# A change to a kernel

A Trainium2 kernel in raw Bass. Each change is traced through the code before it is run; then its result is given, and at the end why.

## The inputs

From the reference program:

~~~python
D_MODEL = 1024
BATCH = 1
SEQ = 512
DEPTH = 1
CHUNK = 64
Q_BLOCK = 128
SB_HEADS = 8
SB_HD = 64
SB_DIM = SB_HEADS * SB_HD
ML_HEADS = 4
ML_HD = 128
ML_DIM = ML_HEADS * ML_HD
CONV_W = 4
MEM_LEN = 256
MEM_HEADS = 4
MEM_HD = 128
MEM_DIM = MEM_HEADS * MEM_HD
N_BRANCH = 3
N_KEYS = 128
N_EXPERTS = N_KEYS * N_KEYS
PEER_HEADS = 8
PEER_QDIM = 256
PEER_HALF = PEER_QDIM // 2
PEER_TOPK = 16
PEER_BLOCK = 128
EPS = 1e-6
IN_COLS = 3 * SB_DIM + 3 * ML_DIM + 2 * ML_HEADS + ML_DIM + MEM_DIM + N_BRANCH * D_MODEL
kernel_name = "hybrid_stickbreak_mlstm_memxattn_peer"
_drawn_inputs = setup_inputs
def setup_inputs(seed: int = 0) -> dict:
    key = jax.random.key(seed)
    ks = jax.random.split(key, 26)
    def nrm(k, shape, scale):
        return jax.random.normal(k, shape, jnp.float32) * scale
    L = DEPTH
    return {
        "x": nrm(ks[0], (BATCH, SEQ, D_MODEL), 1.0),
        "mem": nrm(ks[1], (BATCH, MEM_LEN, D_MODEL), 1.0),
        "g_mix": 1.0 + nrm(ks[2], (L, D_MODEL), 0.1),
        "w_in": nrm(ks[3], (L, D_MODEL, IN_COLS), D_MODEL ** -0.5),
        "b_igate": nrm(ks[4], (L, ML_HEADS), 0.1),
        "b_fgate": 3.0 + nrm(ks[5], (L, ML_HEADS), 0.5),
        "conv_w": nrm(ks[6], (L, CONV_W, 2 * ML_DIM), 0.5),
        "conv_b": nrm(ks[7], (L, 2 * ML_DIM), 0.02),
        "ml_norm_g": 1.0 + nrm(ks[8], (L, ML_HD), 0.1),
        "mem_norm_g": 1.0 + nrm(ks[9], (L, D_MODEL), 0.1),
        "w_mem_kv": nrm(ks[10], (L, D_MODEL, 2 * MEM_DIM), D_MODEL ** -0.5),
        "q_norm_g": 1.0 + nrm(ks[11], (L, MEM_HD), 0.1),
        "k_norm_g": 1.0 + nrm(ks[12], (L, MEM_HD), 0.1),
        "w_sb_o": nrm(ks[13], (L, SB_DIM, D_MODEL), SB_DIM ** -0.5),
        "w_ml_o": nrm(ks[14], (L, ML_DIM, D_MODEL), ML_DIM ** -0.5),
        "w_mem_o": nrm(ks[15], (L, MEM_DIM, D_MODEL), MEM_DIM ** -0.5),
        "b_gate": nrm(ks[16], (L, N_BRANCH * D_MODEL), 0.1),
        "w_out": nrm(ks[17], (L, D_MODEL, D_MODEL), D_MODEL ** -0.5),
        "g_ffn": 1.0 + nrm(ks[18], (L, D_MODEL), 0.1),
        "w_peer_q": nrm(ks[19], (L, D_MODEL, PEER_HEADS * PEER_QDIM), D_MODEL ** -0.5),
        "peer_k1": nrm(ks[20], (L, PEER_HEADS, N_KEYS, PEER_HALF), PEER_HALF ** -0.5),
        "peer_k2": nrm(ks[21], (L, PEER_HEADS, N_KEYS, PEER_HALF), PEER_HALF ** -0.5),
        "peer_u": nrm(ks[22], (L, N_EXPERTS, D_MODEL), D_MODEL ** -0.5),
        "peer_v": nrm(ks[23], (L, N_EXPERTS, D_MODEL), 0.5),
    }
def setup_inputs(seed=0):
    import zlib
    import numpy as np
    out = dict(_drawn_inputs(seed))
    spreads = {}
    factors = {'b_igate': 64.0, 'conv_b': 3.348, 'q_norm_g': 3.16, 'k_norm_g': 3.259}
    for name, (base, spread) in spreads.items():
        noise = np.random.default_rng([zlib.crc32(name.encode()), seed]).standard_normal(out[name].shape)
        drawn = base * np.exp(spread * noise) if base else spread * noise
        out[name] = __import__('jax').numpy.asarray(drawn.astype(out[name].dtype))
    for name, factor in factors.items():
        out[name] = (out[name] * factor).astype(out[name].dtype)
    return out
~~~

## The kernel

This version passes the check below. Parts that the changes do not touch are left out, as marked.

~~~python
from contextlib import ExitStack
import concourse.bass as bass
import numpy as np
from concourse import mybir
F32 = mybir.dt.float32
F32R = mybir.dt.float32r
BF16 = mybir.dt.bfloat16
U32 = mybir.dt.uint32
ALU = mybir.AluOpType
ACT = mybir.ActivationFunctionType
AX = mybir.AxisListType
P = 128
T = 512
TT = T // P
D = 1024
KD = D // P
MEM = 256
MT = MEM // P
SBH, SBD = 8, 64
MLH = 4
NH = 4
HD = 128
BANK = 512
CAUSAL_AT = [0, 512, 1024, 896]
# ... lines 25 to 29 left out
NKEYS = 128
NEG = -3.0e38
GT = 8
PAIR = 2
# ... lines 34 to 40 stand in the diff
N_GATE = N_TOP + PER_BLOCK * (NBLK // 4)
PAIRS = SBH // 2
MASKED = -1.0e30
EARLY = (N_GATE + 8, N_GATE + 12, N_GATE + 16)
SPREAD = 128.0
KEEP = 1.0 - 1.0 / SPREAD
I_T, I_IF, I_N, I_KV, I_G, I_BR, I_OUT, I_PQ = 0, 16, 17, 33, 41, 65, 77, 85
# ... lines 48 to 54 left out
DVE_LOW = (0, I_IF + 1) + tuple(I_KV + d for d in (1, 2, 4, 5, 7, 8, 10, 11)) + (I_PQ - 1,)
# ... lines 56 to 58 left out
def weights_of(n):
    if n in KV_AT:
        n = I_KV + KV_AT.index(n)
    elif I_KV <= n < I_G + GATES_IN_KV:
# ... lines 63 to 68 stand in the diff
    if isinstance(value, int) and value <= 0:
        return
    eng.wait_ge(sem, value)
def build(nc, A, out, gates_dram, pre_dram, acts_dram):
    ctx = ExitStack()
    with ctx:
        def sb(name, cols, dt=F32, rows=P):
            return ctx.enter_context(nc.sbuf_tensor(name, [rows, cols], dt))
        def sem(name):
            return ctx.enter_context(nc.semaphore(name))
        ident = sb("ident", P)
# ... lines 80 to 82 left out
        eps_col = sb("eps_col", 1)
        cols = sb("cols", NCOLS)
        qg_scaled = sb("qg_scaled", 1)
        bif = sb("bif", 2, rows=4)
        sums = sb("sums", 64)
        roots = sb("roots", 64)
        rstd = sb("rstd", 64)
# ... lines 90 to 93 left out
        def carve(name, at, size, dt=F32):
            assert at + size <= STORE, (name, at + size)
            with ExitStack() as held:
                if at:
                    held.enter_context(nc.sbuf_tensor("before_" + name, [P, at], F32))
                place[name] = held.enter_context(nc.sbuf_tensor(name, [P, size], dt))
            return place[name][:, :]
# ... lines 101 to 126 left out
        rstd_b = carve("rstd_b", 51344, T)
# ... lines 128 to 141 left out
        gate_s = carve("gate_s", 45072, 4096)
        merged_r = carve_r("merged_r", 30720, 8192)
        h_res = carve("h_res", 0, 4096)
        hT_r = carve_r("hT_r", 38912, 8192)
# ... lines 146 to 152 stand in the diff
        u_raw = [carve(f"uraw{s}", at, 1024) for s, at in enumerate((12288, 13312, 22528, 23552))]
        u_pairs = [carve_r(f"u_r{s}", at, 2048) for s, at in enumerate((24576, 10240, 18432, 20480))]
        act_stage = carve("act_stage", 8192, 2048)
        qryT = carve("qryT", 26624, 2048)
# ... lines 157 to 166 left out
        onehots = [carve(f"onehots{i}", at, n * 512) for i, (at, n) in enumerate(((27648, 13), (47104, 6), (14336, 6)))]
# ... lines 168 to 182 left out
        h3 = h_res.rearrange("p (t d) -> p t d", d=D)
# ... lines 184 to 214 left out
        r_abs, r_f, r_lf, r_b, r_a, r_max, r_m, r_zero = (row(n) for n in range(8))
        r_all3 = r_all.rearrange("p (h t) -> p h t", t=T)
        S_X, S_Q, S_K, S_ML, S_H = 0, 6, 22, 30, 46
# ... lines 218 to 236 left out
        vr = vraw.rearrange("p (s c) -> p s c", c=D)
# ... lines 238 to 249 left out
        iota3 = iota_exp.bitcast(BF16).rearrange("p (k t) -> p k t", t=PAIR)
        ps = ctx.enter_context(nc.psum_tensor("ps", [P, 8 * BANK], F32))
        def bank(b, n=1):
            return ps[:, b * BANK:(b + n) * BANK]
# ... lines 254 to 260 stand in the diff
        mem_in = sem("mem_in")
        squared, rooted, scaled = sem("squared"), sem("rooted"), sem("scaled")
        turned, xT_hi, xT_out, memT_hi, memT_out = (
            sem("turned"), sem("xT_hi"), sem("xT_out"), sem("memT_hi"), sem("memT_out"))
        act_step, dve_step = sem("act_step"), sem("dve_step")
        w_in = [sem(f"w_in{s}") for s in range(4)]
# ... lines 267 to 273 stand in the diff
        pre_back = [sem(f"pre_back{s}") for s in range(4)]
        y_hi, y_lo, m_hi, m_lo = sem("y_hi"), sem("y_lo"), sem("m_hi"), sem("m_lo")
        if_ln = sem("if_ln")
        rows_made, thr_made, cols_turned, cols_out = sem("rows_made"), sem("thr_made"), sem("cols_turned"), sem("cols_out")
# ... lines 278 to 292 left out
        h_rooted, h_widened, hn_made, hT_done, hT_hi, hT_out = (
            sem("h_rooted"), sem("h_widened"), sem("hn_made"), sem("hT_done"), sem("hT_hi"), sem("hT_out"))
# ... lines 295 to 324 left out
        def _(pool):
            pool.memset(ident[:, :], 0.0).then_inc(const_set, 1)
            pool.memset(neg_tri[:, :], -1.0).then_inc(const_set, 1)
            pool.memset(neg_ones[:, :], -1.0).then_inc(const_set, 1)
            pool.memset(eps_col[:, :], EPS).then_inc(const_set, 1)
# ... lines 330 to 373 left out
            for i, done in ((0, if_low), (32, w_lo_ready)):
                pool.tensor_tensor(hi_k[:, :, 64 + i:64 + i + MLH], raw_k[:, :, i:i + MLH],
                                   hi_k[:, :, i:i + MLH].bitcast(F32), ALU.subtract).then_inc(done, 1)
# ... lines 377 to 383 left out
            low_ws(I_G + 18, I_PQ - 1 - I_G - 18)
            low_ws(I_PQ, ITEMS - I_PQ)
# ... lines 386 to 393 left out
        def _(sp):
            def load_x(i):
                sp.dma_start(xs3[:, i, :], A["x"][i * P:(i + 1) * P, :]).then_inc(x_in[i], 16)
            def load_item(n, s, skip=0, made_by_dve=1):
                wait_low_w(sp, n - 4, made_by_dve)
                w = weights_of(n) if isinstance(n, int) else n + skip
# ... lines 400 to 409 stand in the diff
                load_item(s, s)
            sp.dma_start(mems3, A["mem"].rearrange("(t p) d -> p t d", p=P)).then_inc(mem_in, 16)
            sp.dma_start(wf_raw.rearrange("p (k c) -> p k c", c=MLH),
                         A["w"][I_IF + 1].rearrange("p (k c) -> p k c", c=P)[:, :, 0:MLH]).then_inc(if_in, 16)
            sp.wait_ge(w_pool, 2)
            for n in range(4, 6):
                load_item(n, n % 4)
            sp.wait_ge(rstd_made, 1)
            sp.dma_start(acts_dram[1, 0, :].rearrange("(p t) -> p t", p=P), rstd[:, 0:TT]).then_inc(row_out, 16)
            sp.wait_ge(row_out, 16)
            sp.dma_start(rstd_p, acts_dram[1, 0, :].partition_broadcast(P)).then_inc(row_in, 16)
            for n in range(6, 8):
                load_item(n, n % 4)
            with sp.Fori(2, I_IF // 4) as i:
                for s in range(4):
                    load_item(i * 4 + s, s)
# ... lines 426 to 431 left out
            sp.dma_start(acts_dram[0, 0:4, :], r_max).then_inc(row_out, 16)
            loaded = I_KV - 1
            for m in range(24):
# ... lines 435 to 437 left out
                if m == 1:
                    sp.wait_ge(row_out, 32)
                    sp.dma_start(r_all, acts_dram[0, 0:4, :].rearrange("h t -> (h t)").partition_broadcast(P)
                                 ).then_inc(row_in, 16)
# ... lines 442 to 452 left out
            sp.dma_start(xa3, A["x"].rearrange("(t p) d -> p t d", p=P)).then_inc(xa_in, 16)
            for p in range(4, 12):
                load_item(I_BR + p, (I_BR + p) % 4)
                load_pre(p)
            def load_items(first, last, made_by_dve):
                with sp.Fori((first - I_OUT) // 4, (last - I_OUT) // 4) as i:
                    for s in range(4):
                        load_item(i * 4 + (I_OUT + s), (I_OUT + s) % 4, 1, made_by_dve)
            load_items(I_OUT, I_PQ, MIX_LOW)
            for n in range(I_PQ, I_PQ + 4):
# ... lines 463 to 475 stand in the diff
                    wait_low_u(sp, n - 4)
                sp.dma_start(u_raw[s], A["u"][n]).then_inc(u_in[s], 16)
            def load_v(n, s):
                at_least(sp, v_lo, n - 3)
                sp.dma_start(vr[:, s, :], A["v"][n]).then_inc(v_in[s], 16)
# ... lines 481 to 488 left out
            def load_act(n, s):
                at_least(sp, w_full, n - 3)
                sp.dma_start(ai3[:, s, :], acts_dram[n]).then_inc(act_back[s], 16)
            sp.wait_ge(item_done, I_OUT)
            for n in range(2):
                load_u(n, n)
            sp.wait_ge(hT_done, KD)
            for n in range(2, 4):
                load_u(n, n)
            def spill(n, s):
                sp.wait_ge(gelu_done, n + 1)
                sp.dma_start(acts_dram[n], as3[:, s, :]).then_inc(act_stored[s], 16)
# ... lines 501 to 551 left out
            for t in range(TT - 1):
                sp.wait_ge(flushed, t + 1)
                sp.dma_start(out[t * P:(t + 1) * P, :], h3[:, t, :]).then_inc(stored, 16)
            for h in range(2):
                c_ = slice(h * BANK, (h + 1) * BANK)
                sp.wait_ge(flushed, TT + h)
                sp.dma_start(out[(TT - 1) * P:TT * P, c_], h3[:, TT - 1, c_]).then_inc(stored, 16)
            sp.wait_ge(stored, 16 * (TT + 1))
        @block.tensor
        def _(pe):
            def turn(dst, src, rows_=P):
                return pe.transpose(dst, src, ident[0:rows_, 0:rows_])
            def take_item(n, made_by_dve=1):
                wait_low_w(pe, n, made_by_dve)
            def first_item(n, act, high, low, turn_last):
# ... lines 567 to 587 left out
                ins.then_inc(item_done, 1)
            def t_item(n, s, b, act, made_by_dve=1):
                take_item(n, made_by_dve)
                for k in range(KD):
                    for ww, wa in PARTS:
                        ins = pe.matmul(bank(b), wr4[:, s, ww, k * P:(k + 1) * P], act[:, wa, k, :],
                                        start=k == 0 and ww + wa == 0, stop=k == KD - 1 and ww == 1)
                ins.then_inc(item_done, 1)
            def n_item(n, s, j, b0, act, tiles, landed=None):
                take_item(n)
                for k in range(2):
                    if landed is not None:
                        pe.wait_ge(landed, (2 * j + k) // 2 + 1)
                    for t in range(tiles):
                        for ww, wa in PARTS:
                            ins = pe.matmul(bank(b0 + t), act[:, wa, 2 * j + k, t * P:(t + 1) * P],
                                            wr4[:, s, ww, k * BANK:(k + 1) * BANK],
                                            start=j == 0 and k == 0 and ww + wa == 0,
                                            stop=j == 3 and k == 1 and ww == 1, skip_group_check=True)
# ... lines 607 to 616 stand in the diff
                    ins.then_inc(turned, 1)
            def last_x():
# ... lines 619 to 626 stand in the diff
            first_item(0, xr4, xT_hi, xT_out, last_x)
            for n in range(1, 4):
                t_item(n, n % 2, n, xr4)
            pe.wait_ge(scaled, MT)
            for k in range(KD):
                for i in range(MT):
                    ins = turn(bank(4 + k // 2)[:, (k % 2 * MT + i) * P:(k % 2 * MT + i + 1) * P],
# ... lines 634 to 642 left out
            for k in range(KD):
# ... lines 644 to 646 left out
            ins.then_inc(item_done, 1)
            for b in range(4):
                if b == 0:
                    pe.wait_ge(memT_out, KD)
# ... lines 651 to 674 left out
            def turn_rows():
                pe.wait_ge(thr_made, 1)
                pe.wait_ge(y_out, PAIRS - 1)
                for i, r in enumerate((r_a, r_m)):
                    for t in range(TT):
                        at = (i * TT + t) * 4
                        ins = turn(bank(6)[:, at:at + 4], r[:, t * P:(t + 1) * P], 4)
                ins.then_inc(cols_turned, 1)
            def causal(s, kt, q0=None):
                q0 = kt if q0 is None else q0
                at = s * 3 * BANK + CAUSAL_AT[kt] + (q0 - kt) * P
# ... lines 686 to 743 left out
            def ml_values(h):
                pe.wait_ge(w_ready, h + 1)
                for t in range(TT):
                    at = (h % 2 * 3 + t // 2) * BANK + (t % 2) * (HD + 1)
# ... lines 748 to 759 left out
            pe.wait_ge(num_out, MLH)
# ... lines 761 to 771 left out
            def mem_scores(h):
                at_least(pe, mexp_ready, h - 1)
                for t in range(TT):
                    at = (h % 2) * 2 * BANK + t * MEM
# ... lines 776 to 808 left out
            def branch(b):
                pe.wait_ge(y_lo, b + 1)
                for i in range(4):
                    n, b0 = I_BR + i, 2 * i
                    take_item(b * 4 + n, MIX_LOW)
                    if isinstance(b, int) and b == 0:
                        pe.wait_ge(*((mlT_out, 2), (mlT_out, MLH), (mpT_out, NH), (my_out, NH))[i])
                    else:
                        pe.wait_ge(br_used, b * 8 + (2 * i - 6))
                    for e in range(2):
                        for k in range(4):
                            for ww, wa in PARTS:
                                at = (wa * 4 + k) * T
# ... lines 822 to 824 left out
                    ins.then_inc(item_done, 1)
# ... lines 826 to 834 left out
            def turn_second(t):
                pe.wait_ge(h_out, TT + t + 1)
                for k in range(4, KD):
                    turn_block(t, k)
            for b in range(2):
                pe.wait_ge(br_used, 20 + 4 * b)
                for j in range(4):
# ... lines 842 to 844 left out
                    if n == I_OUT + 4:
                        pe.wait_ge(h_out, TT)
# ... lines 847 to 864 left out
            out_part(2, 3).then_inc(item_done, 1)
# ... lines 866 to 869 left out
            out_part(3, 3).then_inc(item_done, 1)
# ... lines 871 to 873 left out
            pe.wait_ge(w_hi_ready, I_PQ)
# ... lines 875 to 890 left out
            ins.then_inc(item_done, 1)
# ... lines 892 to 897 left out
                                    start=True, stop=True)
                ins.then_inc(score_done, 1)
            for n in range(4):
                if n:
# ... lines 902 to 907 stand in the diff
                pe.wait_ge(pq_out, n - 3)
                t_item(I_PQ + n, (I_PQ + n) % 2, n % 4, hr4)
                for g in SCORES_AFTER.get(n, ()):
                    key_scores(g, g % 4)
            key_scores(15, 3)
            def turn_lists(t):
                pe.wait_ge(list_ready, t + 1)
                at_least(pe, list_out, t)
                for n in range(3):
                    ins = turn(bank(2)[:, n * P:(n + 1) * P], lists[t % 2].out[:, n, :])
# ... lines 918 to 943 left out
            pe.wait_ge(x2_made, KD)
# ... lines 945 to 948 left out
            def gate_group(g, s):
                pe.wait_ge(oh_ready, g + 1)
                at_least(pe, gate_out, g if s % 4 == 0 else g - 2)
                for q in range(GT):
                    for w in range(2):
                        at = (2 + 2 * (s % 4 % 3)) * BANK + q * P
# ... lines 955 to 996 left out
        def _(act):
            steps = [0]
            def link(ins):
                steps[0] += 1
                ins.then_inc(act_step, 1)
                act.wait_ge(act_step, steps[0])
# ... lines 1003 to 1008 left out
            for dst, src in ((tri_r, neg_tri[:, :]), (ones_r, neg_ones[:, :]), (ident_bf, ident[:, :]), (mask_bf, mask)):
                act.activation(dst, src, ACT.Copy).then_inc(sb_consts, 1)
# ... lines 1011 to 1015 left out
            def mem_norm():
# ... lines 1017 to 1019 left out
                act.activation(roots[:, TT:S_Q], sums[:, TT:S_Q], ACT.Sqrt, bias=eps_col[:, :],
                               scale=1.0 / D).then_inc(rooted, 1)
            def high_w(n, q):
                act.wait_ge(w_in[q], (n // 4 + 1) * 16 if isinstance(n, int) else n * 4 + (16 - 4 * q))
                at_least(act, item_done, n - 1)
                act.activation(wr4[:, q % 2, 0, :], raw3[:, q, :], ACT.Copy).then_inc(w_hi_ready, 1)
            act.wait_ge(w_half, 16)
            act.activation(wr4[:, 0, 0, 0:D // 2], raw3[:, 0, 0:D // 2], ACT.Copy).then_inc(w_hi_ready, 1)
            act.wait_ge(params_in, 16)
            for k in range(KD):
                act.wait_ge(turned, k + 1)
                act.activation(xr4[:, 0, k, :], block_bank(k), ACT.Copy,
                               scale=cols[:, C_MIX + k:C_MIX + k + 1]).then_inc(xT_hi, 1)
            square_x(3)
            act.wait_ge(squared, 1)
            act.activation(roots[:, 0:TT], sums[:, 0:TT], ACT.Sqrt, bias=eps_col[:, :], scale=1.0 / D).then_inc(rooted, 1)
# ... lines 1036 to 1039 left out
            def project(i, last=False):
                for s in range(4):
                    if last and s == 2:
                        act.wait_ge(if_in, 32)
                        act.wait_ge(w_in[I_IF % 4], (I_IF // 4 + 1) * 16)
                        link(act.activation(raw3[:, I_IF % 4, :].rearrange("p (k c) -> p k c", c=P)[:, :, 32:32 + MLH],
                                            wf_raw.rearrange("p (k c) -> p k c", c=MLH), ACT.Copy))
                    high_w(i * 4 + (s + 2), (s + 2) % 4)
            with act.Fori(1, I_IF // 4 - 1) as i:
# ... lines 1049 to 1057 stand in the diff
            high_w(I_N + 2, (I_N + 2) % 4)
            act.activation(r_abs, r_abs, ACT.Ln, bias=1.0).then_inc(if_ln, 1)
            for b in range(4):
                for j in range(4):
                    n = I_N + 4 * b + j + 2
                    if n > I_N + 2:
# ... lines 1064 to 1071 left out
            act.activation(roots[:, S_Q:S_ML], sums[:, S_Q:S_ML], ACT.Sqrt, bias=eps_col[:, :],
                           scale=1.0 / HD).then_inc(qk_rooted, 1)
# ... lines 1074 to 1077 left out
            def ln_pair(p):
# ... lines 1079 to 1084 left out
                for h in range(2):
                    act.wait_ge(act_step, steps[0] - 1 + h)
                    act.activation(lk[h], lk[h], ACT.Ln, bias=1.0).then_inc(ln_ready, 1)
            def hi_part(h):
                act.wait_ge(*((keep_ready, h + 1) if h < 2 else (keep_summed, h - 1)))
                act.activation(lkr[0][h % 2], lk[h % 2], ACT.Copy).then_inc(keep_hi, 1)
# ... lines 1091 to 1098 left out
            for p in range(PAIRS):
# ... lines 1100 to 1107 left out
                if p == 0:
                    act.wait_ge(rows_made, 1)
                    act.activation(r_m, r_m, ACT.Exp, scale=-1.0).then_inc(thr_made, 1)
            for h in range(MLH):
                act.wait_ge(d_ready, h + 1)
                act.activation(ew[h], ew[h], ACT.Exp, scale=-1.0).then_inc(e_ready, 1)
# ... lines 1114 to 1117 left out
            act.activation(roots[:, S_ML:S_H], sums[:, S_ML:S_H], ACT.Sqrt, bias=eps_col[:, :],
                           scale=1.0 / HD).then_inc(ml_rooted, 1)
            high_ws(I_G + 22)
            act.wait_ge(qk_normed, 1)
            for h in range(NH):
                act.wait_ge(qkT_done, h + 1)
                act.activation(mem_qT3[:, h, :], bank(h), ACT.Copy, scale=qg_scaled[:, 0:1]).then_inc(qkT_out, 1)
            act.wait_ge(qkT_done, NH + 1)
            act.activation(mem_kT, bank(4, 2), ACT.Copy, scale=cols[:, C_KG:C_KG + 1]).then_inc(qkT_out, 1)
            act.wait_ge(y_out, PAIRS)
            act.activation(y_r[:, 0:2048], y_sbT, ACT.Copy).then_inc(y_hi, 1)
            high_ws(I_G + 23)
            def mem_exp(h):
                act.wait_ge(mmax_ready, h + 1)
                at_least(act, mpT_done, h - 1)
                for t in range(TT):
                    at = (h % 2) * 2 * BANK + t * MEM
                    d = 8 + (h % 2) * 4 + t
                    ins = act.activation(probs[h % 2][:, t * MEM:(t + 1) * MEM], ps[:, at:at + MEM], ACT.Exp,
                                         bias=den[:, (h % 2) * 4 + t:(h % 2) * 4 + t + 1], accum_out=den[:, d:d + 1])
# ... lines 1138 to 1141 left out
            for h in range(NH):
                act.wait_ge(mpT_done, h + 1)
                at_least(act, my_done, h - 1)
                act.activation(probsT[:, h % 2, :, :], bank(4, 2).rearrange("p (m t) -> p m t", t=T),
                               ACT.Copy).then_inc(mpT_out, 1)
# ... lines 1147 to 1150 left out
            for h in range(MLH):
                act.wait_ge(mlT_done, h + 1)
                act.activation(yT[1][:, h, :], bank(h), ACT.Copy, scale=cols[:, C_MLG:C_MLG + 1]).then_inc(mlT_out, 1)
            act.wait_ge(mlT_out, MLH)
            act.activation(y_r[:, 4096:6144], y_mlT, ACT.Copy).then_inc(y_hi, 1)
            act.wait_ge(my_out, NH)
            act.wait_ge(y_lo, 2)
            act.activation(y_r[:, 8192:10240], y_memT, ACT.Copy).then_inc(y_hi, 1)
# ... lines 1159 to 1165 left out
            def merged_hi(q):
                act.wait_ge(gated, 10 + 2 * q)
                act.activation(merged_r[:, q * D:(q + 1) * D], mergedT[:, q * D:(q + 1) * D], ACT.Copy).then_inc(m_hi, 1)
# ... lines 1169 to 1177 left out
            def square_h(b, t):
                c_ = S_H + 4 * (1 - b) + t
                act.wait_ge(h_out, b * TT + t + 1)
                return act.activation(junk[:, 0:BANK], h3[:, t, b * BANK:(b + 1) * BANK], ACT.Square,
                                      accum_out=sums[:, c_:c_ + 1])
            def high_h(k):
                act.wait_ge(hT_done, k + 1)
                act.activation(hr4[:, 0, k, :], bank(k if k < 4 else k - 3), ACT.Copy,
                               scale=cols[:, C_FFN + k:C_FFN + k + 1]).then_inc(hT_hi, 1)
            for n in range(I_OUT + 2, I_PQ):
                high_w(n, n % 4)
                if n == I_OUT + 5:
                    for t in range(TT):
                        link(square_h(0, t))
                if n == I_OUT + 6:
                    for k in range(4):
# ... lines 1194 to 1205 stand in the diff
                act.wait_ge(h_widened, k + 1)
                act.activation(hn3[:, k, :], hw3[:, k % 4, :], ACT.Copy, scale=1.0 / SPREAD).then_inc(hn_made, 1)
            def score_copy(g, s):
                act.wait_ge(score_done, g + 1)
                at_least(act, score_used, g - 1)
                act.activation(sc3[:, s % 2, :], bank(4 + s % 2), ACT.Copy).then_inc(score_out, 1)
            def high_u(n, s):
                act.wait_ge(u_in[s], (n - s) * 4 + 16 if isinstance(n, int) else n * 4 + (16 - 4 * s))
                at_least(act, u_done, n - 3)
                act.activation(u2[s][:, 0, :], u_raw[s], ACT.Copy, scale=KEEP).then_inc(u_hi, 1)
            def query(n):
                act.wait_ge(item_done, I_PQ + n + 1)
                at_least(act, score_done, n - 3)
                act.activation(qryT3[:, n % 4, :], bank(n % 4), ACT.Copy).then_inc(pq_out, 1)
                if n < 14:
                    high_w(I_PQ + n + 2, (I_PQ + n + 2) % 4)
                if n == 14:
# ... lines 1223 to 1231 stand in the diff
                    act.wait_ge(act_stored[s], (n - s) * 4 if isinstance(n, int) else n * 4 - 4 * s)
                act.activation(as3[:, s, :], bank(s % 2), ACT.Gelu).then_inc(gelu_done, 1)
            for n in range(16):
                query(n)
            act.wait_ge(item_done, ITEMS)
            high_u(1, 1)
            score_copy(15, 15)
            def gate_exp(t):
                act.wait_ge(cand_top, t + 1)
                act.activation(lists[t % 2].gate, lists[t % 2].gate, ACT.Exp,
                               scale=rstd[:, S_H + t:S_H + t + 1]).then_inc(cand_exp, 1)
# ... lines 1243 to 1249 left out
            def gate_copy(g, i):
                act.wait_ge(gate_done, g + 1)
                act.activation(stage4[:, i // 4 % 2, :, (i % 4) * GT:(i % 4 + 1) * GT],
                               bank(2 + 2 * (i % 4 % 3), 2).rearrange("p (q k) -> p k q", k=NKEYS),
                               ACT.Copy).then_inc(gate_out, 1)
# ... lines 1255 to 1272 left out
            def prepare(n, s):
                act.wait_ge(v_in[s], (n - s) * 4 + 16 if isinstance(n, int) else n * 4 + (16 - 4 * s))
                at_least(act, down_done, n - 3)
                act.activation(v2[s][:, 0, :], vr[:, s, :], ACT.Copy, scale=KEEP).then_inc(v_hi, 1)
                act.wait_ge(w_full, n + 1)
                act.activation(w2[:, s, 0, :], wf[:, s % 2, :], ACT.Copy, scale=1.0 / SPREAD).then_inc(w_hi, 1)
# ... lines 1279 to 1292 left out
        def _(dve):
            steps = [0]
            def link(ins):
                steps[0] += 1
                ins.then_inc(dve_step, 1)
                dve.wait_ge(dve_step, steps[0])
# ... lines 1299 to 1301 left out
            dve.scalar_tensor_tensor(out=work[:, D:2 * D], in0=xs3[:, 2, :], scalar=1.0, in1=xs3[:, 2, :], op0=ALU.mult,
                                     op1=ALU.mult, accum_out=sums[:, 2:3]).then_inc(squared, 1)
# ... lines 1304 to 1310 left out
            dve.wait_ge(params_in, 16)
# ... lines 1312 to 1318 left out
            dve.reciprocal(rstd[:, 0:TT], roots[:, 0:TT]).then_inc(rstd_made, 1)
            dve.wait_ge(rooted, 2)
            link(dve.reciprocal(rstd[:, TT:S_Q], roots[:, TT:S_Q]))
            for i in range(MT):
                dve.tensor_scalar(mems3[:, i, :], mems3[:, i, :], rstd[:, TT + i:TT + i + 1], None,
                                  ALU.mult).then_inc(scaled, 1)
            dve.wait_ge(row_in, 16)
            link(dve.tensor_copy(rstd_b.rearrange("q (t p) -> q t p", p=P), rstd_p.rearrange("q (p t) -> q t p", p=P)))
            for n in range(4):
                dve.wait_ge(item_done, n + 1)
                dve.scalar_tensor_tensor(out=projT3[:, n, :], in0=bank(n), scalar=SBD ** -0.5, in1=rstd_b,
                                         op0=ALU.mult, op1=ALU.mult).then_inc(proj_out, 1)
            for k in range(KD):
                g_ = cols[:, C_MEM + k:C_MEM + k + 1]
                dve.wait_ge(turned, KD + k // 2 * 2 + 2)
                src = bank(4 + k // 2)[:, k % 2 * MEM:(k % 2 + 1) * MEM]
                dve.tensor_scalar(mr4[:, 0, k, :], src, g_, None, ALU.mult).then_inc(memT_hi, 1)
                dve.wait_ge(memT_hi, k + 1)
                dve.scalar_tensor_tensor(out=mr4[:, 1, k, :], in0=src, scalar=g_,
                                         in1=mr4[:, 0, k, :].bitcast(F32), op0=ALU.mult,
                                         op1=ALU.subtract).then_inc(memT_out, 1)
            def conv(g):
# ... lines 1341 to 1343 left out
                w = [cols[:, C_CONVW + g * 4 + k:C_CONVW + g * 4 + k + 1] for k in range(4)]
                link(dve.tensor_scalar(y_, x_, w[3], cols[:, C_CONVB + g:C_CONVB + g + 1], ALU.mult, ALU.add))
                for k in range(3):
                    lag = 3 - k
                    ins = dve.scalar_tensor_tensor(out=y_[:, lag:T], in0=x_[:, 0:T - lag], scalar=w[k],
                                                   in1=y_[:, lag:T], op0=ALU.mult, op1=ALU.add)
                    if k < 2:
                        link(ins)
                ins.then_inc(conv_done, 1)
            with dve.Fori(1, I_IF // 4) as i:
                for s in range(4):
# ... lines 1355 to 1365 stand in the diff
            link(dve.tensor_tensor(r_lf, r_f, r_abs, ALU.subtract))
            link(dve.tensor_tensor_scan(r_b, r_lf, r_zero, 0.0, ALU.add, ALU.add))
            link(dve.scalar_tensor_tensor(out=r_a, in0=r_max, scalar=bif[:, 0:1], in1=r_b,
                                          op0=ALU.add, op1=ALU.subtract))
            link(dve.tensor_tensor_scan(r_max, r_a, r_a, 0.0, ALU.max, ALU.max))
            dve.tensor_tensor(r_m, r_b, r_max, ALU.add).then_inc(rows_made, 1)
            natural = [sb_v3, None, ml_o3, mem_q3]
            for b in range(4):
                conv(2 * b)
                conv(2 * b + 1)
                dve.wait_ge(item_done, I_N + 4 * b + 4)
                for t in range(TT):
                    src = bank(4 * (1 - b % 2) + t)
                    if b == 1:
                        ins = dve.tensor_scalar(ml_v4[:, t, :, 0:HD], src.rearrange("p (h c) -> p h c", c=HD),
                                                rstd[:, t:t + 1], None, ALU.mult)
# ... lines 1382 to 1389 left out
            dve.tensor_reduce(sums[:, S_Q:S_K], qk_squares[:, 0:2048].rearrange("p (g c) -> p g c", c=HD), AX.X,
                              ALU.add).then_inc(qk_squared, 1)
            def take_gate(m):
                dve.wait_ge(item_done, gate_at(m) + 1)
                at_least(dve, pre_stored[m % 2], m // 2 * 16)
                dve.tensor_tensor(pre_stage[:, (m % 2) * T:(m % 2 + 1) * T], bank(gate_bank(m)), rstd_b,
                                  ALU.mult).then_inc(pre_out, 1)
            def take_kv(t):
                dve.wait_ge(item_done, KV_AT[4 * (t // MT) + 3] + 1)
                dst = mem_k3 if t < MT else mem_v3
                dve.tensor_copy(dst[:, t % MT, :], bank((4, 2)[t // MT] + t % MT)).then_inc(n_out, 1)
# ... lines 1401 to 1407 left out
            dve.tensor_reduce(sums[:, S_K:S_ML], qk_squares[:, 2048:3072].rearrange("p (g c) -> p g c", c=HD), AX.X,
                              ALU.add).then_inc(qk_squared, 1)
# ... lines 1410 to 1424 left out
            dve.tensor_tensor(k_, k_, spread(rstd[:, S_K:S_ML], 8, HD), ALU.mult).then_inc(qk_normed, 1)
# ... lines 1426 to 1428 left out
            def keep(h):
                dve.wait_ge(ln_ready, h + 1)
                dve.scalar_tensor_tensor(out=lk[h % 2], in0=region(h % 2), scalar=0.0, in1=lk[h % 2],
                                         op0=ALU.max, op1=ALU.add).then_inc(keep_ready, 1)
# ... lines 1433 to 1435 left out
                for k in (2, 1):
                    at = CAUSAL_AT[k] + P
# ... lines 1438 to 1448 left out
            def decay(h):
                if h == 0:
                    dve.wait_ge(row_in, 32)
# ... lines 1452 to 1478 left out
            def weigh(h):
                dve.wait_ge(e_masked, h + 1)
                dve.wait_ge(s_ready, h + 1)
                dve.scalar_tensor_tensor(out=ew[h], in0=region(h % 2), scalar=HD_SCALE, in1=ew[h],
                                         op0=ALU.mult, op1=ALU.mult).then_inc(w_ready, 1)
            def divide(h):
# ... lines 1485 to 1492 left out
                for t in range(TT):
                    at = (h % 2 * 3 + t // 2) * BANK + (t % 2) * (HD + 1)
# ... lines 1495 to 1504 left out
            dve.wait_ge(num_out, MLH)
            link(dve.tensor_tensor(squares, y_ml, y_ml, ALU.mult))
            dve.tensor_reduce(sums[:, S_ML:S_H], squares.rearrange("p (g c) -> p g c", c=HD), AX.X,
                              ALU.add).then_inc(ml_squared, 1)
# ... lines 1509 to 1514 left out
            dve.tensor_tensor(y_ml, y_ml, ml_o, ALU.mult).then_inc(ml_normed, 1)
# ... lines 1516 to 1521 left out
            def mem_share(h):
# ... lines 1523 to 1526 left out
                dve.tensor_tensor(p_, p_, spread(den[:, 16 + n4:20 + n4], 4, MEM), ALU.mult).then_inc(mp_ready, 1)
# ... lines 1528 to 1547 left out
            def gate_branch(b, i):
                dve.wait_ge(item_done, b * 4 + (I_BR + i + 1))
                dve.wait_ge(sig_done, b * 4 + (i + 1))
                for e in range(2):
                    g = 2 * i + e
                    g_ = gate_s3[:, i, e * T:(e + 1) * T]
                    dve.tensor_tensor(mergedT3[:, g, :] if b == 0 else g_, bank(g), g_, ALU.mult).then_inc(br_used, 1)
                if b == 0:
                    return
                for e in range(2):
# ... lines 1558 to 1560 left out
                    dve.tensor_tensor(m_, m_, g_, ALU.add).then_inc(gated, 1)
            def merged_lo(q):
                dve.wait_ge(m_hi, q + 1)
                dve.tensor_tensor(merged_r[:, 4096 + q * D:4096 + (q + 1) * D], mergedT[:, q * D:(q + 1) * D],
                                  merged_r[:, q * D:(q + 1) * D].bitcast(F32), ALU.subtract).then_inc(m_lo, 1)
# ... lines 1566 to 1574 left out
            def add_x(b, t):
                c_ = slice(b * BANK, (b + 1) * BANK)
                dve.tensor_tensor(h3[:, t, c_], bank(4 * b + t), xa3[:, t, c_], ALU.add).then_inc(h_out, 1)
            def low_h(k):
                dve.wait_ge(hT_hi, k + 1)
                dve.scalar_tensor_tensor(out=hr4[:, 1, k, :], in0=bank(k if k < 4 else k - 3),
                                         scalar=cols[:, C_FFN + k:C_FFN + k + 1], in1=hr4[:, 0, k, :].bitcast(F32),
                                         op0=ALU.mult, op1=ALU.subtract).then_inc(hT_out, 1)
            dve.wait_ge(item_done, I_OUT + 4)
            for t in range(TT):
                add_x(0, t)
            for k in range(4):
                low_h(k)
            low_w(I_PQ - 1)
            for t in range(TT):
                if t < TT - 1:
                    dve.wait_ge(out_tile, t + 1)
# ... lines 1592 to 1612 stand in the diff
                at_least(dve, x2_made, k - 2)
                for i in (k, k + 1):
                    ins = dve.tensor_tensor(hs3[:, i % 2, :], hr4[:, 0, i, :].bitcast(F32), hr4[:, 1, i, :].bitcast(F32),
                                            ALU.add)
                link(ins)
                for i in (k, k + 1):
                    dve.scalar_tensor_tensor(out=hw3[:, i % 4, :], in0=hs3[:, i % 2, :], scalar=SPREAD, in1=rstd_h,
                                             op0=ALU.mult, op1=ALU.mult).then_inc(h_widened, 1)
            def second_of(k):
                for i in (k, k + 1):
# ... lines 1623 to 1630 stand in the diff
                    return x[:, g * width:(g + 1) * width]
                for g in range(n):
                    ins = dve.max(vals[g][:, 0:8], at(src, g))
                link(ins)
                for g in range(n):
                    dve.max_index(idx[g][:, 0:8], vals[g][:, 0:8], at(src, g))
                    ins = dve.match_replace(at(src2, g), vals[g][:, 0:8], at(src, g), NEG)
                link(ins)
                for g in range(n):
                    ins = dve.max(vals[g][:, 8:16], at(src2, g))
                link(ins)
                for g in range(n):
                    ins = dve.max_index(idx[g][:, 8:16], vals[g][:, 8:16], at(src2, g))
# ... lines 1644 to 1676 left out
            def finish_lists(t):
                L = lists[t % 2]
                for n in range(2):
                    i_ = L.top.rearrange("p (h s i) -> p h s i", s=2, i=TOPK)[:, :, n, :]
                    pk = pick[n].rearrange("p (h r i) -> p h r i", r=TOPK, i=TOPK)
                    ins = dve.tensor_tensor(pk, pk, i_.unsqueeze(2).broadcast_to([P, PH, TOPK, TOPK]), ALU.mult)
                link(ins)
                for n in range(2):
                    dve.tensor_reduce(L.out[:, n, :], pick[n].rearrange("p (q i) -> p q i", i=TOPK), AX.X, ALU.add)
                dve.wait_ge(cand_exp, t + 1)
                e_ = L.gate.rearrange("p (h r) -> p h r", r=TOPK)
                link(dve.tensor_reduce(g_sum, e_, AX.X, ALU.add))
                link(dve.reciprocal(g_rec, g_sum))
                dve.tensor_tensor(L.out[:, 2, :].rearrange("p (h r) -> p h r", r=TOPK), e_, spread(g_rec, PH, TOPK),
                                  ALU.mult).then_inc(list_ready, 1)
            def take_lists(t):
                c_ = slice(t * P, (t + 1) * P)
                dve.wait_ge(list_turned, t + 1)
                dve.tensor_copy(e_bf[:, 0:2, c_], bank(2)[:, 0:2 * P].rearrange("p (n t) -> p n t", t=P))
                link(dve.tensor_copy(e_bf[:, 2, c_], bank(2)[:, 2 * P:3 * P]))
                dve.tensor_tensor(e_bf[:, 3, c_], bank(2)[:, 2 * P:3 * P], e_bf[:, 2, c_],
# ... lines 1698 to 1707 stand in the diff
                if t >= 1:
                    finish_lists(t - 1)
                winners(t)
                if t >= 1:
# ... lines 1712 to 1716 left out
            def one_hots(g, i):
# ... lines 1718 to 1729 left out
                dve.tensor_tensor(oh_tiles[3 * s + 2], oh_spare, rows_of(3), ALU.mult).then_inc(oh_ready, 1)
# ... lines 1731 to 1752 left out
            def prepare_four(c, par, first=0, last=CH):
                for s in range(first, last):
# ... lines 1755 to 1759 left out
                    dve.tensor_tensor(wf[:, s % 2, :].rearrange("p (b t) -> p b t", t=BLK),
                                      ai3[:, s, :].rearrange("p (b t) -> p b t", t=BLK), g4[:, par, :, s, :],
                                      ALU.mult).then_inc(w_full, 1)
# ... lines 1763 to 1766 left out
                    dve.scalar_tensor_tensor(out=w2[:, s, 1, :], in0=w2[:, s, 0, :].bitcast(F32),
                                             scalar=-KEEP * SPREAD, in1=wf[:, s % 2, :], op0=ALU.mult,
                                             op1=ALU.add).then_inc(w_lo, 1)
# ... lines 1770 to 1780 left out
            for q in range(TT - 1):
                dve.wait_ge(tile_done, q + 1)
                dve.scalar_tensor_tensor(out=h3[:, q, :], in0=bank(2 * q, 2), scalar=SPREAD, in1=h3[:, q, :],
                                         op0=ALU.mult, op1=ALU.add).then_inc(flushed, 1)
            for h in range(2):
                c_ = slice(h * BANK, (h + 1) * BANK)
                dve.wait_ge(tile_done, TT + h)
                dve.scalar_tensor_tensor(out=h3[:, TT - 1, c_], in0=bank(2 * TT - 2 + h), scalar=SPREAD,
                                         in1=h3[:, TT - 1, c_], op0=ALU.mult, op1=ALU.add).then_inc(flushed, 1)
def layouts(I):
    def f(n):
        return np.asarray(I[n])
    def cols(v):
# ... lines 1794 to 1825 left out
def kernel(**inputs):
# ... lines 1827 to 1835 left out
    acts_dram = nc.dram_tensor("acts_out", (N_PRE - RING, P, T), F32, kind="Internal").ap()
# ... lines 1837 to 1839 left out
~~~

## The check

Each version is built for the chip and then run in the instruction-level simulator with its race detector on. The run must end, and the outputs must be finite and agree with the reference within bounds. A version can fail by a data race, a semaphore race, a deadlock, NaN or inf, wrong values, a read of memory that it has not written, or a refusal by the build. The simulator fills memory that was never written with NaN and refuses most reads of bytes that still belong to an earlier tile. The race detector takes semaphore waits and drains, with what follows from them, as order. Queue order serves between TensorE's matmuls and transposes, except in the row-tile case below; on another engine it does not order a compute instruction's write after an earlier compute instruction's read, whatever the distance. It also counts as data races, when nothing orders them, two engines on one PSUM bank and 32-partition quadrant, reads included; two matmuls from different row tiles of one tiling mode into one bank and quadrant; and two Pool instructions in which different Q7 cores both read or both write the same 16 partitions, the cores being counted from each operand's start partition. A wait on an engine's compute instruction covers its earlier compute instructions. Most reads of SBUF or PSUM bytes last written under another tensor's name are refused, padding included.

## Change 1, to the kernel above

~~~diff
--- before.py
+++ after.py
@@ -34,7 +34,7 @@
 BLK = 32
 NBLK = T // BLK
 CH = 4
-WARM_TURNS, SPARE_TURNS = 8, 4
+WARM_TURNS = 8
 NCH = NKEYS // CH
 RING, N_PRE = 0, NKEYS
 N_TOP, PER_BLOCK = 56, 12
@@ -63,6 +63,8 @@
         n = I_G + (n - I_KV - 2) // 3
     return n + 1 if n > I_IF else n
 SCORES_AFTER = {1: (0,), 3: (1, 2), 5: (3, 4), 7: (5, 6), 9: (7, 8), 11: (9, 10), 13: (11, 12), 14: (13,), 15: (14,)}
+HN_AFTER = {6: (0, 1), 7: (2, 3), 10: (4, 5), 11: (6, 7)}
+WIDE_AFTER, X2_AFTER = {0: 0, 1: 2, 4: 4, 5: 6}, {3: (0, 2), 7: (4, 6)}
 EXP_AFTER, TURN_AFTER = (10, 20, 31, 44), (20, 33, 45, 52)
 C_MIX, C_MEM, C_FFN, C_BGATE, C_CONVW, C_CONVB, C_MLG, C_QG, C_KG, NCOLS = 0, 8, 16, 24, 48, 80, 88, 89, 90, 91
 def at_least(eng, sem, value):
@@ -146,7 +148,7 @@
         hn_r = carve_r("hn_r", 4096, 4096)
         x_two = carve_r("x_two", 34816, 4096)
         rstd_h = carve("rstd_h", 34304, T)
-        rstd_q = carve("rstd_q", 48128, T)
+        rstd_q = carve("rstd_q", 47104, P)
         junk = carve("junk", 47104, 1024)
         h_sum = carve("h_sum", 48128, 2 * T)
         h_wide = carve("h_wide", 49152, 4 * T)
@@ -254,7 +256,7 @@
         def block_bank(k):
             return bank(k + 1 if k < KD - 1 else 1)
         const_set, const_made = sem("const_set"), sem("const_made")
-        row_out, row_in, if_in, f_row = sem("row_out"), sem("row_in"), sem("if_in"), sem("f_row")
+        row_out, row_in, if_in = sem("row_out"), sem("row_in"), sem("if_in")
         if_low, f_sum = sem("if_low"), sem("f_sum")
         params_in, keys_in, xa_in = sem("params_in"), sem("keys_in"), sem("xa_in")
         x_in = [sem(f"x_in{i}") for i in range(TT)]
@@ -267,7 +269,7 @@
         w_hi_ready, w_lo_ready, item_done = sem("w_hi_ready"), sem("w_lo_ready"), sem("item_done")
         w_lo_dve, w_pool, w_half = sem("w_lo_dve"), sem("w_pool"), sem("w_half")
         rstd_made = sem("rstd_made")
-        h_squared, h_rstd = sem("h_squared"), sem("h_rstd")
+        h_squared, h_rstd, h_row = sem("h_squared"), sem("h_rstd"), sem("h_row")
         proj_out, n_out, pq_out, h_out, out_tile = sem("proj_out"), sem("n_out"), sem("pq_out"), sem("h_out"), sem("out_tile")
         pre_out, sig_done, br_used, gated = sem("pre_out"), sem("sig_done"), sem("br_used"), sem("gated")
         pre_stored = [sem(f"pre_stored{s}") for s in range(2)]
@@ -400,10 +402,10 @@
                 sp.dma_start(raw3[:, s, :], A["w"][w]).then_inc(w_in[s], 16)
             load_x(0)
             load_x(1)
-            sp.dma_start(cols[:, :], A["cols"]).then_inc(params_in, 16)
             load_x(2)
             sp.dma_start(raw3[:, 0, 0:D // 2], A["w"][0][:, 0:D // 2]).then_inc(w_half, 16)
             load_x(3)
+            sp.dma_start(cols[:, :], A["cols"]).then_inc(params_in, 16)
             sp.dma_start(raw3[:, 0, D // 2:D], A["w"][0][:, D // 2:D]).then_inc(w_in[0], 16)
             sp.dma_start(bif[:, :], A["bif"]).then_inc(if_in, 16)
             for s in range(1, 4):
@@ -463,13 +465,12 @@
                 load_item(n, n % 4)
             sp.wait_ge(h_out, 2 * TT)
             sp.dma_start(keysT3, A["keysT"]).then_inc(keys_in, 16)
-            load_item(I_PQ + 4, (I_PQ + 4) % 4)
-            sp.wait_ge(h_rstd, 1)
-            sp.dma_start(acts_dram[2, 0, :].rearrange("(p t) -> p t", p=P), rstd[:, S_H:S_H + TT]).then_inc(row_out, 16)
+            for n in range(I_PQ + 4, I_PQ + 8):
+                load_item(n, n % 4)
+            sp.wait_ge(h_row, 1)
+            sp.dma_start(acts_dram[2, 0, :].rearrange("(t p) -> t p", p=P), rstd_q[0:TT, :]).then_inc(row_out, 16)
             sp.wait_ge(row_out, 48)
-            sp.dma_start(rstd_q, acts_dram[2, 0, :].partition_broadcast(P)).then_inc(row_in, 16)
-            for n in range(I_PQ + 5, I_PQ + 8):
-                load_item(n, n % 4)
+            sp.dma_start(rstd_h, acts_dram[2, 0, :].partition_broadcast(P)).then_inc(row_in, 16)
             load_items(I_PQ + 8, ITEMS, len(DVE_LOW))
             def load_u(n, s):
                 if not isinstance(n, int) or n >= 4:
@@ -607,10 +608,8 @@
                 ins.then_inc(item_done, 1)
             pe.wait_ge(const_set, CONSTS)
             pe.wait_ge(const_made, 4)
-            def warm(count):
-                for i in range(count):
-                    turn(bank(0)[:, 0:P], ident[:, :])
-            warm(WARM_TURNS)
+            for i in range(WARM_TURNS):
+                turn(bank(0)[:, 0:P], ident[:, :])
             def turn_x(i, k):
                 ins = turn(block_bank(k)[:, i * P:(i + 1) * P], xs3[:, i, k * P:(k + 1) * P])
                 if i == TT - 1:
@@ -619,8 +618,6 @@
                 for i in range(TT):
                     turn_x(i, KD - 1)
             for i in range(TT):
-                if i == TT - 1:
-                    warm(SPARE_TURNS)
                 pe.wait_ge(x_in[i], 16)
                 for k in range(KD - 1):
                     turn_x(i, k)
@@ -902,6 +899,9 @@
                     t_item(I_PQ + n, (I_PQ + n) % 2, n, hr4)
                 if n == 1:
                     pe.wait_ge(keys_in, 16)
+                if n == 2:
+                    pe.wait_ge(h_rstd, 1)
+                    turn(bank(6)[0:TT, 0:P], rstd[:, S_H:S_H + TT]).then_inc(h_rstd, 1)
                 for g in SCORES_AFTER.get(n, ()):
                     key_scores(g, g)
             for n in range(4, 16):
@@ -1049,9 +1049,6 @@
                 project(i)
             project(I_IF // 4 - 1, last=True)
             high_w(I_N + 1, (I_N + 1) % 4)
-            act.wait_ge(item_done, I_N)
-            for dst, at in ((r_zero, 32), (r_f, 96), (r_max, 64)):
-                act.activation(dst, bank(0)[at:at + MLH, :], ACT.Copy).then_inc(f_row, 1)
             act.wait_ge(f_sum, 1)
             link(act.activation(r_abs, r_zero, ACT.Abs, bias=bif[:, 1:2]))
             link(act.activation(r_abs, r_abs, ACT.Exp, scale=-1.0))
@@ -1194,12 +1191,9 @@
                         high_h(k)
                     link(act.activation(roots[:, 60:61], eps_col[:, :], ACT.Sqrt))
             high_w(I_PQ, I_PQ % 4)
-            link(square_h(1, 0))
-            square_h(1, 1).then_inc(h_squared, 1)
+            for t in range(2):
+                link(square_h(1, t))
             high_w(I_PQ + 1, (I_PQ + 1) % 4)
-            act.wait_ge(h_squared, 2)
-            act.activation(roots[:, S_H:S_H + TT], sums[:, S_H:S_H + TT], ACT.Sqrt, bias=eps_col[:, :],
-                           scale=1.0 / D).then_inc(h_rooted, 1)
             for k in range(4, KD):
                 high_h(k)
             def high_hn(k):
@@ -1223,9 +1217,18 @@
                     high_u(0, 0)
                 for g in SCORES_AFTER.get(n, ()):
                     score_copy(g, g)
-                if n < KD // 2:
-                    high_hn(2 * n)
-                    high_hn(2 * n + 1)
+                if n == 0:
+                    link(square_h(1, 2))
+                    square_h(1, 3).then_inc(h_squared, 1)
+                if n == 1:
+                    act.wait_ge(h_squared, 2)
+                    act.activation(roots[:, S_H:S_H + TT], sums[:, S_H:S_H + TT], ACT.Sqrt, bias=eps_col[:, :],
+                                   scale=1.0 / D).then_inc(h_rooted, 1)
+                if n == 3:
+                    act.wait_ge(h_rstd, 2)
+                    act.activation(rstd_q[0:TT, :], bank(6)[0:TT, 0:P], ACT.Copy).then_inc(h_row, 1)
+                for k in HN_AFTER.get(n, ()):
+                    high_hn(k)
             def gelu(n, s):
                 act.wait_ge(u_done, n + 1)
                 if not isinstance(n, int) or n >= 4:
@@ -1355,11 +1358,15 @@
                     dve.wait_ge(item_done, i * 4 + (s + 1))
                     dve.tensor_tensor(projT[:, bass.ds((i * 4 + s) * T, T)], bank(s), rstd_b, ALU.mult).then_inc(proj_out, 1)
             low_w(I_IF + 1)
-            dve.wait_ge(f_row, 3)
-            link(dve.tensor_tensor(r_zero, r_zero, r_f, ALU.add))
-            dve.tensor_tensor(r_zero, r_zero, rstd_b[0:MLH, :], ALU.mult).then_inc(f_sum, 1)
-            link(dve.tensor_tensor(r_max, r_max, bank(0)[0:MLH, :], ALU.add))
-            link(dve.tensor_tensor(r_max, r_max, rstd_b[0:MLH, :], ALU.mult))
+            dve.wait_ge(item_done, I_N)
+            def scaled_row(dst, at):
+                return dve.tensor_tensor(dst, bank(0)[at:at + MLH, :], rstd_b[at:at + MLH, :], ALU.mult)
+            scaled_row(r_zero, 32)
+            link(scaled_row(r_f, 96))
+            dve.tensor_tensor(r_zero, r_zero, r_f, ALU.add).then_inc(f_sum, 1)
+            scaled_row(r_a, 0)
+            link(scaled_row(r_max, 64))
+            link(dve.tensor_tensor(r_max, r_max, r_a, ALU.add))
             dve.wait_ge(if_ln, 1)
             link(dve.tensor_scalar(r_f, r_zero, bif[:, 1:2], 0.0, ALU.add, ALU.min))
             dve.memset(r_zero, 0.0)
@@ -1592,21 +1599,13 @@
                 else:
                     dve.wait_ge(item_done, I_OUT + 8)
                 add_x(1, t)
-            for t in range(2, TT):
-                dve.wait_ge(h_out, TT + t + 1)
-                h_ = h3[:, t, BANK:D]
-                ins = dve.scalar_tensor_tensor(out=junk[:, BANK:D], in0=h_, scalar=1.0, in1=h_, op0=ALU.mult, op1=ALU.mult,
-                                               accum_out=sums[:, S_H + t:S_H + t + 1])
-                link(ins)
+            for k in range(4, KD):
+                low_h(k)
             dve.wait_ge(h_squared, 1)
             dve.tensor_tensor(sums[:, S_H:S_H + TT], sums[:, S_H:S_H + TT], sums[:, S_H + TT:S_H + 2 * TT],
                               ALU.add).then_inc(h_squared, 1)
             dve.wait_ge(h_rooted, 1)
             dve.reciprocal(rstd[:, S_H:S_H + TT], roots[:, S_H:S_H + TT]).then_inc(h_rstd, 1)
-            for k in range(4, KD):
-                low_h(k)
-            dve.wait_ge(row_in, 48)
-            link(dve.tensor_copy(rstd_h.rearrange("q (t p) -> q t p", p=P), rstd_q.rearrange("q (p t) -> q t p", p=P)))
             def widen(k):
                 dve.wait_ge(hT_out, k + 2)
                 at_least(dve, h_widened, k)
@@ -1623,8 +1622,6 @@
                     dve.wait_ge(hn_made, i + 1)
                     dve.scalar_tensor_tensor(out=x2[:, i, :], in0=hn3[:, i, :].bitcast(F32), scalar=1.0 - SPREAD,
                                              in1=hw3[:, i % 4, :], op0=ALU.mult, op1=ALU.add).then_inc(x2_made, 1)
-            widen(0)
-            widen(2)
             def top16(vals, idx, width, src, src2):
                 n = len(vals)
                 def at(x, g):
@@ -1698,10 +1695,12 @@
                                   ALU.subtract).then_inc(list_out, 1)
             for g in range(2 * PH):
                 first_lists(g)
-                if g < 4:
-                    second_of(2 * g)
-                if g < 2:
-                    widen(2 * g + 4)
+                if g == 0:
+                    dve.wait_ge(row_in, 48)
+                if g in WIDE_AFTER:
+                    widen(WIDE_AFTER[g])
+                for k in X2_AFTER.get(g, ()):
+                    second_of(k)
             dve.wait_ge(score_used, 2 * PH)
             for t in range(TT):
                 second_lists(t)
~~~

### Trace

1. The hunks in order.
 - Constants: `SPARE_TURNS` goes; `HN_AFTER`, `WIDE_AFTER` and `X2_AFTER` arrive.
 - `rstd_q` moves from 48128 (T wide) to 47104 (P wide).
 - `f_row` goes, `h_row` arrives.
 - The `cols` load moves after `load_x(3)`.
 - SP: items I_PQ+4..+7 load first, then a wait on `h_row`, a store of `rstd_q[0:TT]` to `acts_dram[2,0]`, and a broadcast into `rstd_h`.
 - PE: the spare warm turns go; at n==2 a transpose of `rstd` goes to bank 6.
 - ACT: the three `f_row` copies go; squares, Sqrt, row copy and `high_hn` move into `query`.
 - DVE: `scaled_row` reads bank 0 directly; two squares and the `rstd_h` copy go; `widen` and `second_of` are spread over the `first_lists` loop.

2. `cols` and warm turns. Users of `cols` still wait `params_in, 16`; the transfer only comes later in SP's queue, with nothing before it that needs it. The removed turns wrote scratch in bank 0, and no printed line reads them.

3. Gate rows. Does `scaled_row` meet an illegal operand or a stale read? Its inputs are `bank(0)[at:at+4]` in PSUM and `rstd_b[at:at+4]` in SBUF, both starting at partition 32, 96, 0 or 64. Only one input is PSUM and only one is SBUF, so the two-SBUF-quadrant hazard does not arise. `item_done >= I_N` covers the PE writes. `link(scaled_row(r_f, 96))` waits for the DVE instruction and so for `r_zero` before it; `link(scaled_row(r_max, 64))` covers `r_a`. `f_sum` follows the sum that ACT's Abs reads. With ACT gone from bank 0, only DVE reads it there. PE's wait before reusing that bank is in left-out lines.

4. Squares and root. `square_h(1, t)` for t = 0, 1, 2 is linked; t = 3 increments `h_squared` to 1. DVE waits 1, adds the halves, makes it 2; ACT waits 2 in `query(1)`, then Sqrt sets `h_rooted`. All `junk` writes are ordered. DVE gets `h_squared` from `query(0)`, which needs item I_PQ, which needs the `hT_out` parts; `low_h(4..7)` now stands before DVE's wait, so that circle is open.

5. Transpose on PE at n==2. The source is `rstd[:, S_H:S_H+4]`, [128,4]; the result is [4,128] in `bank(6)[0:4, 0:128]`, with the 128x128 identity. Row t, column p is token t*128+p, so the store "(t p) -> t p" gives natural order and `rstd_h` needs no later reshuffle. Bank 6 was last read by `add_x(1, 2)` on DVE, earlier than the reciprocal that PE waits on with `h_rstd >= 1`. `key_scores` results are read from banks 4 and 5, and query items use 0..3. Counts on `h_rstd`: DVE gives 1, PE gives 2, and PE increments only after seeing 1, so neither wait has two possible sources.

6. Can PE's wait at n==2 starve? It needs `h_rooted` from the end of `query(1)`. That query needs item I_PQ+1, `score_done >= 1` (key_scores(0), at PE n==1) and `high_w(I_PQ+3)`. All precede PE's wait. It closes.

7. `rstd_q` at 47104 overlaps `junk`. ACT's last `junk` write is covered by its wait on `h_squared >= 2` before the copy to `rstd_q`. The four rows that SP reads are exactly those written under `rstd_q`, after `h_row >= 1`. `rstd_h` at 34304..34816 lies under the old `merged_r`; PE's reads of that are covered through `h_rstd` 2 and `h_row`. Residents of 47104 named in left-out lines cannot be judged.

8. Row return. `row_out` reaches 48 and `row_in` 48, matching DVE's wait at g==0. ACT reaches `h_row` in `query(3)` after score copies 1 and 2. `score_copy(2)` waits `score_used >= 1`, which `first_lists(0)` supplies before DVE's `row_in` wait. SP's loads before `h_row` need low parts up to I_PQ+3, whose high part is made in `query(1)`. No stall here.

9. The same kind of question for the spread `high_hn` and `second_of`: can DVE wait on ACT while ACT waits on DVE? `score_copy(g, s)` does `at_least(act, score_used, g - 1)`, because `sc3` has two slots: g=6 reuses slot 0 from g=4. The final `dve.wait_ge(score_used, 2 * PH)` after 16 `first_lists` calls means one increment per call; the incrementing line itself is left out, but the slot rule and this total fit nothing else.

10. DVE by hand.
 - g=0: `first_lists(0)`, score_used 1, `row_in`, `widen(0)`, h_widened 2.
 - g=1: score_used 2, `widen(2)`, whose `x2_made` bound is 0, h_widened 4.
 - g=2: score_used 3.
 - g=3: score_used 4, then `X2_AFTER[3] = (0, 2)`. `second_of(0)` waits `hn_made` 1 and 2; `second_of(2)` waits `hn_made` 3 and 4.
 - Only after that comes `first_lists(4)`, giving score_used 5.

11. ACT by hand.
 - `query(5)`: copies 3 and 4 need score_used 2 and 3; met.
 - `query(6)`: `HN_AFTER[6]` gives `high_hn(0)`, `(1)`; h_widened is 4, so hn_made becomes 2.
 - `query(7)`: the score loop stands before the `HN_AFTER` loop. `SCORES_AFTER[7] = (5, 6)`: copy 5 needs score_used 4, met; copy 6 needs score_used 5.
 - `high_hn(2)` and `(3)`, which make hn_made 3 and 4, come after copy 6 on the same queue.

12. Does anything else make hn_made 3, or release copy 6? `hn_made` is incremented only in `high_hn`, and `HN_AFTER` places k=2 only at query 7. The fifth `score_used` comes from `first_lists(4)`, which sits behind `second_of(2)` on DVE. Each engine's stream runs in order, so ACT sits at `score_used >= 5` and DVE at `hn_made >= 3`. The circle closes on every schedule.

13. A later place has the same shape: DVE at g=7 asks for hn_made 7 and 8 from query 11, after `score_copy(10)`, which needs score_used 9 from `first_lists(8)`. In the old order `high_hn` sat in queries 0..3, where no score copy needed a list later than the one DVE had finished.

14. Weighing: the printed new accesses in steps 2 to 8 are ordered, with only left-out placement at 47104 and the bank 0 reuse unread. The circle between `score_copy(6)` and `second_of(2)` is certain given one `score_used` increment per list. The forecast is a hang.

Verdict before the run: it deadlocks (chance of passing: 5 in 100).

### Result

The version deadlocked.

~~~text
DeadlockException: Deadlock detected!
simulate(): machine quiescent with 21 timeline(s) still parked — deadlock:
  core 0 I-11568: parked on SemWait { wait: SyncWait { sync_type: semaphore, id: 130, ant_name: Some("w_lo_ready"), wait_mode: sem_ge_reg, wait_value: None, wait_reg: Some("SP_tmp_757") }, receive_overhead_ns: 0 }
  core 0 I-232: parked on SemWait { wait: SyncWait { sync_type: semaphore, id: 129, ant_name: Some("w_hi_ready"), wait_mode: sem_ge_reg, wait_value: None, wait_reg: Some("Pool_tmp_229") }, receive_overhead_ns: 35 }
  core 0 I-4402: parked on SemWait { wait: SyncWait { sync_type: semaphore, id: 141, ant_name: Some("pq_out"), wait_mode: sem_ge_imm, wait_value: Some(9), wait_reg: None }, receive_overhead_ns: 12 }
  core 0 I-8056: parked on SemWait { wait: SyncWait { sync_type: semaphore, id: 211, ant_name: Some("score_used"), wait_mode: sem_ge_imm, wait_value: Some(5), wait_reg: None }, receive_overhead_ns: 8 }
  core 0 I-9837: parked on SemWait { wait: SyncWait { sync_type: semaphore, id: 205, ant_name: Some("hn_made"), wait_mode: sem_ge_imm, wait_value: Some(3), wait_reg: None }, receive_overhead_ns: 7 }
[cut]
~~~

## Trying a fix

Steps 10 to 12 found this fault: `score_used` parked at 5 is ACT's `score_copy(6)`, `hn_made` at 3 is DVE's `second_of(2)`; `pq_out` 9 follows on PE. Step 13 names its twin. Each pair's `high_hn` must precede the unreachable copy; `HN_AFTER` alone does that, leaving DVE's order intact.

~~~diff
--- before.py
+++ after.py
@@ -64,5 +64,5 @@
     return n + 1 if n > I_IF else n
 SCORES_AFTER = {1: (0,), 3: (1, 2), 5: (3, 4), 7: (5, 6), 9: (7, 8), 11: (9, 10), 13: (11, 12), 14: (13,), 15: (14,)}
-HN_AFTER = {6: (0, 1), 7: (2, 3), 10: (4, 5), 11: (6, 7)}
+HN_AFTER = {6: (0, 1, 2, 3), 10: (4, 5, 6, 7)}
 WIDE_AFTER, X2_AFTER = {0: 0, 1: 2, 4: 4, 5: 6}, {3: (0, 2), 7: (4, 6)}
 EXP_AFTER, TURN_AFTER = (10, 20, 31, 44), (20, 33, 45, 52)
~~~

Query 6 follows copy 4, which needs `score_used` 3, and `h_widened` is 4 after g=1, so `hn_made` reaches 4 for DVE's g=3. Query 10 follows copy 8, needing `score_used` 7, which g=6 supplies; `widen(6)` at g=5 gives `h_widened` 8. The four `hw3` slots remain guarded by `x2_made`. Both circles open. The remaining risk is a race over `rstd_q`, bank 6 or later work in left-out lines that the stop hid. Chance of passing: 86 in 100.

The patched version passed the check.

The pass shows that neither circle closes in the patched version; it was not run on a chip. The failed run stopped at the first circle, so the second is known from the printed order alone. It gives up the split of `high_hn` over queries 6 and 7, and over 10 and 11. No order is added between engines, and DVE's tables stand. "Each pair's `high_hn` must precede the unreachable copy" is too strong: moving `second_of(2)` behind `first_lists(4)` and `second_of(6)` behind `first_lists(8)` would open both circles too. No hunk was tested alone.

## Why change 1 failed

The deciding rule comes from the code: each stream stops at its own wait, so nothing queued behind a wait can supply what that wait needs. Before the change, `high_hn` ran in queries 0 to 3. The furthest copy there, `score_copy(2)`, needed only list 0, and DVE had finished that before any `second_of`.

A chip would likely hang too (not run): the Trainium skill's page on debugging hangs names unsatisfiable semaphore waits as a cause.

The trace in hindsight. Steps 10 to 12 decided it, and they hold. Step 1 says that `high_hn` moves into `query`; it stood there already, in queries 0 to 3, and only its queries change. Step 9 inferred one `score_used` increment per list from left-out lines; the parked wait after four lists agrees with it. Step 13's second circle recounts correctly: `hn_made` 7 and 8 from query 11, behind copy 10, which needs 9, while DVE at g = 7 has given 8. The patched version lacks it, since query 10 has no score copy and query 9's copy 8 needs only 7. The doubts of step 14 about 47104 and bank 0 rested on left-out lines; the patched version, whose only edit is `HN_AFTER`, met no complaint there in the simulator.

To carry over. When work is re-spread over two engines' loops by tables, write out each trip's waits in queue order on both sides, and check that a handed-back result does not stand behind a wait that the other engine can meet only after it has that result.
